# A change to a kernel

A Trainium2 kernel in raw Bass. Each change is traced through the code before it is run; then its result is given, and at the end why.

## The inputs

From the reference program:

~~~python
D_MODEL = 1024
BATCH = 1
SEQ = 256
DEPTH = 2
POOL_WINDOWS = (2, 4, 8, 16)
N_POOL_GROUPS = 4
POOL_GROUP_DIM = 64
POOL_WIDTH = N_POOL_GROUPS * POOL_GROUP_DIM
DIFF_HEADS = 6
DIFF_HEAD_DIM = 64
DIFF_V_DIM = 2 * DIFF_HEAD_DIM
DIFF_QK = 2 * DIFF_HEADS * DIFF_HEAD_DIM
DIFF_WIDTH = DIFF_HEADS * DIFF_V_DIM
DIFF_QBLOCK = 128
CONV_CH = 256
CONV_WIDTH = 31
MOBA_HEADS = 6
MOBA_HEAD_DIM = 128
MOBA_WIDTH = MOBA_HEADS * MOBA_HEAD_DIM
MOBA_BLOCK = 256
MOBA_TOPK = 3
MOBA_QCHUNK = 16
MIX_WIDTH = POOL_WIDTH + DIFF_WIDTH
AB_IN = POOL_WIDTH + 2 * DIFF_QK + DIFF_WIDTH
CD_IN = 2 * CONV_CH + 3 * MOBA_WIDTH
D_FF = -(-8 * D_MODEL // (3 * 256)) * 256
N_AB = (DEPTH + 1) // 2
N_CD = DEPTH // 2
EPS = 1e-6
NEG = -1e30
kernel_name = "hybrid_pool_diffattn_conformer_moba_trunk"
_drawn_inputs = setup_inputs
def setup_inputs(seed: int = 0) -> dict:
    key = jax.random.key(seed)
    ks = jax.random.split(key, 20)
    f32 = jnp.float32
    def nrm(k, shape, s):
        return jax.random.normal(k, shape, f32) * s
    return {
        "x": nrm(ks[0], (BATCH, SEQ, D_MODEL), 1.0),
        "norm_mix_g": 1.0 + nrm(ks[1], (DEPTH, D_MODEL), 0.02),
        "norm_ffn_g": 1.0 + nrm(ks[2], (DEPTH, D_MODEL), 0.02),
        "norm_final_g": 1.0 + nrm(ks[3], (D_MODEL,), 0.02),
        "ab_w_in": nrm(ks[4], (N_AB, D_MODEL, AB_IN), D_MODEL ** -0.5),
        "ab_w_out": nrm(ks[5], (N_AB, MIX_WIDTH, D_MODEL), MIX_WIDTH ** -0.5),
        "pool_w": nrm(ks[6], (N_AB, N_POOL_GROUPS, POOL_GROUP_DIM, POOL_GROUP_DIM), POOL_GROUP_DIM ** -0.5),
        "pool_scale": 1.0 + nrm(ks[7], (N_AB, POOL_WIDTH), 0.02),
        "diff_lambda": nrm(ks[8], (N_AB, 4, DIFF_HEAD_DIM), 0.1),
        "diff_subln_g": 1.0 + nrm(ks[9], (N_AB, DIFF_V_DIM), 0.02),
        "cd_w_in": nrm(ks[10], (N_CD, D_MODEL, CD_IN), D_MODEL ** -0.5),
        "cd_w_out": nrm(ks[11], (N_CD, MIX_WIDTH, D_MODEL), MIX_WIDTH ** -0.5),
        "conv_w": nrm(ks[12], (N_CD, CONV_WIDTH, CONV_CH), CONV_WIDTH ** -0.5),
        "conv_b": nrm(ks[13], (N_CD, CONV_CH), 0.02),
        "conv_ln_g": 1.0 + nrm(ks[14], (N_CD, CONV_CH), 0.02),
        "conv_ln_b": nrm(ks[15], (N_CD, CONV_CH), 0.02),
        "ffn_w_gate": nrm(ks[16], (DEPTH, D_MODEL, D_FF), D_MODEL ** -0.5),
        "ffn_w_up": nrm(ks[17], (DEPTH, D_MODEL, D_FF), D_MODEL ** -0.5),
        "ffn_w_down": nrm(ks[18], (DEPTH, D_FF, D_MODEL), D_FF ** -0.5),
    }
def setup_inputs(seed=0):
    import zlib
    import numpy as np
    out = dict(_drawn_inputs(seed))
    spreads = {}
    factors = {'norm_ffn_g': 3.253,
     'norm_final_g': 3.013,
     'pool_scale': 7.182,
     'diff_subln_g': 3.933,
     'conv_b': 5.781,
     'conv_ln_g': 8.0,
     'conv_ln_b': 8.0}
    for name, (base, spread) in spreads.items():
        noise = np.random.default_rng([zlib.crc32(name.encode()), seed]).standard_normal(out[name].shape)
        drawn = base * np.exp(spread * noise) if base else spread * noise
        out[name] = __import__('jax').numpy.asarray(drawn.astype(out[name].dtype))
    for name, factor in factors.items():
        out[name] = (out[name] * factor).astype(out[name].dtype)
    return out
~~~

## The kernel

This version passes the check below. Parts that the changes do not touch are left out, as marked.

~~~python
import math
from contextlib import ExitStack
import concourse.bass as bass
from concourse import mybir
F32 = mybir.dt.float32
F32R = mybir.dt.float32r
BF16 = mybir.dt.bfloat16
ALU = mybir.AluOpType
ACT = mybir.ActivationFunctionType
AX_X = mybir.AxisListType.X
P = 128
HALVES = 2
# ... lines 13 to 29 left out
NCH = 11
SEVEN_AT = ((5,), (5,))
SPARE = RAW_SLOTS
def places():
    loads, preps, place = [], [], {}
# ... lines 35 to 43 left out
        place[key] = len(preps)
# ... lines 45 to 50 left out
    for l in range(2):
# ... lines 52 to 57 left out
        for i in range(NCH):
            if i in SEVEN_AT[l]:
# ... lines 60 to 62 left out
                b11 = load(("block", l, i, 0), x)
                b12 = load(("block", l, i + 1, 0), y)
                b22 = load(("block", l, i + 1, 1), z)
                b21 = load(("block", l, i, 1), SPARE)
# ... lines 67 to 72 left out
                down = load(("down", l, i - 1), SPARE)
# ... lines 74 to 99 left out
def trunk(nc, x, x_cols, norm_mix_g, norm_ffn_g, norm_final_g, params_in, slabs, out):
    SEQ, D = x.shape
    KC = D // P
# ... lines 103 to 111 left out
    loads, preps, place = places()
# ... lines 113 to 119 left out
    def up_slab(l, i):
        return place["up", l, i, 0]
    def down_slab(l, i):
        return place["down", l, i]
    def seven_no(l, i):
        return len(SEVEN_AT[0]) * l + SEVEN_AT[l].index(i)
    def in_seven(l, i):
        return i in SEVEN_AT[l] or i - 1 in SEVEN_AT[l]
    ctx = ExitStack()
    with ctx:
# ... lines 130 to 176 left out
        forms = spare[:, :].rearrange("p (h k t) -> p h k t", h=HALVES, k=KC)
        bank = ctx.enter_context(nc.psum_tensor("bank", [P, 8, 512], F32))
# ... lines 179 to 193 left out
        xT_hi, xT_lo = (xT[:, :, s, :, :].rearrange("p k n t -> p n k t") for s in range(2))
        act_sb = work[:, 0:4, :].rearrange("p (n b) k -> p n (b k)", b=2)
        gate_up = work[:, 4:12, :].rearrange("p (n m b) k -> p n m (b k)", n=2, m=2)
# ... lines 197 to 228 left out
        low_copied = sem("low_copied")
        norm_kept = sem("norm_kept")
# ... lines 231 to 239 left out
        slab_used = sem("slab_used")
# ... lines 241 to 253 left out
        xt_hi = sem("xt_hi")
        xt_lo = sem("xt_lo")
# ... lines 256 to 288 left out
        up_done = sem("up_done")
        tanh_done = sem("tanh_done")
        gated = sem("gated")
        act_ready = sem("act_ready")
        act_t = sem("act_t")
        summed = sem("summed")
# ... lines 295 to 300 left out
        def pow_no(kind, a, b=0):
            return POWS.index((kind, a, b)) + 1
        def slot(s):
            return s % SLOTS
        def raw_of(r, c=slice(0, SLAB)):
            return spare[:, c] if r == SPARE else raw[:, r, c]
        def norm_no(st, half=0, b=0):
            return 4 * (st - 1) + 2 * half + b
        SEVEN_HALF, SEVEN_CHUNK, SEVEN_TURN_BANK = (0, 1, 1, 0), (0, 1, 0, 1), (7, 4, 6, 7)
        EDGE = (0, 1)
        LAST_ACT = (2, (NCH - 1) % 2)
        TURNED = [2 * j + half for j in EDGE for half in range(HALVES)]
        def up_no(l, i):
            return (len(EDGE) + 2) * l + EDGE.index(i) + 1
        def last_up_no(q):
            return len(EDGE) + q + 1
        def turn_no(l, n):
            return len(TURNED) * l + 4 * (len(SEVEN_AT[0]) if l else 0) + TURNED.index(n) + 1
        def seven_turn_no(l, i, j):
            return len(TURNED) * (l + 1) + 4 * seven_no(l, i) + j + 1
        def sum_no(l, n):
            i, q = divmod(n, 2)
            return (2 * (NCH - len(EDGE)) - 4 * len(SEVEN_AT[0])) * l \
                + 2 * (i - len(EDGE) - 2 * sum(a < i for a in SEVEN_AT[l])) + q + 1
# ... lines 325 to 328 left out
        def _(sp):
            def load(n):
                key, r, free = loads[n]
                for what, count in free or ():
                    sp.wait_ge({"lo": lo_ready, "forms": forms_ready, "sum": block_sum}[what], count)
# ... lines 334 to 350 left out
            def load_gain(st):
                g = [norm_ffn_g[0:1, :], norm_mix_g[1:2, :], norm_ffn_g[1:2, :], norm_final_g][st - 1]
                if st > 1:
                    sp.wait_ge(normed, norm_no(st))
# ... lines 355 to 375 left out
            for b in range(2):
                c = slice(b * HALFD, (b + 1) * HALFD)
                sp.wait_ge((normed, last_scaled)[b], (norm_no(4) + 1, 1)[b])
                sp.dma_start(out[0:P, c], h[:, 0, c]).then_inc(out_stored, 16)
            sp.wait_ge(normed, norm_no(4) + 2)
            sp.dma_start(out[P:2 * P, 3 * D // 4:], h[:, 1, 3 * D // 4:]).then_inc(out_stored, 16)
            sp.wait_ge(normed, norm_no(4) + 3)
# ... lines 383 to 419 left out
        def _(act):
            A = nc.scalar.activation
            def split_hi(s):
                r, made = preps[s]
                if FIRST_SLABS <= s < PARTED:
                    part_his(s)
                act.wait_ge(raw_loaded[r], made)
                if s >= SLOTS:
                    act.wait_ge(slab_used, s - SLOTS + 1)
                c = slice((FIRST_PARTS * 512 if s < FIRST_SLABS else SLAB // 2) if s < PARTED else 0, SLAB)
                A(w_hi[:, s % SLOTS, c], raw_of(r, c), ACT.Copy).then_inc(hi_ready, 1)
            def split_sum_hi(l, i, m):
                s = place[("t1", "t3", "t2", "t4")[m], l, i]
                act.wait_ge(block_sum, 4 * seven_no(l, i) + m + 1)
                act.wait_ge(slab_used, s - SLOTS + 1)
                A(w_hi[:, s % SLOTS, :], raw_of(preps[s][0]), ACT.Copy).then_inc(hi_ready, 1)
            def part_his(s, p=0):
                act.wait_ge(first_loaded[FIRST_PARTS * s + p] if s < FIRST_SLABS else half_loaded[s - FIRST_SLABS], 16)
                c = slice(p * 512, (p + 1) * 512) if s < FIRST_SLABS else slice(0, SLAB // 2)
                A(w_hi[:, s, c], raw[:, s % RAW_SLOTS, c], ACT.Copy).then_inc(part_hi, 1)
# ... lines 440 to 503 left out
            def probT_evac(l, j):
                g = 3 * l + j
                for hd in range(1 + l):
                    act.wait_ge(prob_t, 2 * g + hd + 1)
                    A(probT[:, hd, :, :].rearrange("p b q -> p (b q)"), bank[:, PROB_T_BANKS[j][hd], 0:3 * P],
                      ACT.Copy).then_inc(probT_a, 1)
# ... lines 510 to 515 left out
            def y_hi_evac(l, j):
                act.wait_ge(y_t, 3 * l + j + 1)
                A(yT_hi[:, :, 2 + 2 * j:4 + 2 * j, :],
                  bank[:, Y_BANK[l][j], :].rearrange("p (h k t) -> p h k t", h=2, k=2), ACT.Copy).then_inc(y_hi, 1)
            def mix0_act():
# ... lines 521 to 524 left out
                for half in range(HALVES):
                    act.wait_ge(pow_done, pow_no("norm", 0, half))
                    act.wait_ge(slab_used, 2)
                    A(v[:, half, 0:512], bank[:, 4 + half, :], ACT.Copy, scale=rstd[:, half:half + 1])\
                        .then_inc(nat_copied, 1)
                for half in range(HALVES):
                    act.wait_ge(slab_used, 4)
# ... lines 532 to 541 left out
                A(u_in[:, :, UPAD:], bank[:, 6, :].rearrange("p (c t) -> p c t", c=2), ACT.Copy).then_inc(branch_act, 1)
# ... lines 543 to 559 left out
                for c in range(2):
                    A(yT_hi[:, :, c, :], bank[:, POOL_BANK, c * 256:(c + 1) * 256].rearrange("p (h t) -> p h t", h=2),
                      ACT.Copy, scale=chan[:, c, TAPS + 3:TAPS + 4]).then_inc(branch_act, 1)
# ... lines 563 to 571 left out
            def mix1_act():
                m, o, f = mix0[1], out0[1], ffn0[1]
                def gate_tanh(half):
                    act.wait_ge(*((nat_done, 1) if half == 0 else (slab_used, m + 2)))
                    A(tmp_t[:, half, :], bank[:, 4, 256:512], ACT.Tanh, scale=0.5).then_inc(branch_act, 1)
                def v_evac(half):
                    act.wait_ge(*((nat_done, 2) if half == 0 else (slab_used, m + 4)))
                    A(v[:, half, 0:512], bank[:, 5, :], ACT.Copy).then_inc(nat_copied, 1)
                def last_v_evac(half):
                    act.wait_ge(*((nat_done, 3) if half == 0 else (slab_used, m + 5)))
                    A(v[:, half, 512:768], bank[:, 4 + half, 0:256], ACT.Copy).then_inc(nat_copied, 1)
# ... lines 583 to 632 left out
                A(yT_hi[:, :, 0:2, :].rearrange("p h c t -> p c h t"),
                  conv_acc.rearrange("p c (h t) -> p c h t", h=2), ACT.Copy, scale=0.5).then_inc(branch_act, 1)
# ... lines 635 to 641 left out
            def last_scale(half):
# ... lines 643 to 645 left out
                A(h[:, half, c], gained[:, 1 - half, :], ACT.Copy, scale=rstd[:, half:half + 1]).then_inc(last_scaled, 1)
            def ffn_act(l):
                U = 2 * NCH * l
                def tanh(i, half, p):
                    if half == 0:
                        act.wait_ge(up_done, up_no(l, i))
                    else:
                        act.wait_ge(slab_used, up_slab(l, i) + 2)
                    A(tmp_t[:, p, :], bank[:, 4 + p, 0:256], ACT.Tanh, scale=0.5).then_inc(tanh_done, 1)
                def at_hi_evac(n, p, ip, half):
# ... lines 656 to 668 stand in the diff
                split_his(f + 5)
                tanh(0, 1, 0)
                split_his(f + 6, f + 7)
                at_hi_evac(1, 1, 1, 0)
                tanh(1, 1, 1)
                at_hi_evac(2, 0, 0, 1)
                at_hi_evac(3, 1, 1, 1)
                def pair_low(i, q):
                    if l == 0 and i == NCH - 1:
                        act.wait_ge(up_done, last_up_no(q))
                    else:
                        act.wait_ge(slab_used, up_slab(l, i) + q + 1)
                    act.wait_ge(act_ready, U + 2 * i + q - 1)
                    b = 4 + 2 * q
                    A(gate_up[:, q, :, :], bank[:, b:b + 2, SEQ:2 * SEQ], ACT.Copy).then_inc(low_copied, 1)
                def gate_tanh(n, q):
                    act.wait_ge(summed, sum_no(l, n))
                    A(act_sb[:, q, :], gate_up[:, q, 0, :], ACT.Tanh, scale=0.5).then_inc(tanh_done, 1)
                def act_hi(n, q, ip):
# ... lines 688 to 719 stand in the diff
                def seven_copy(a):
                    act.wait_ge(slab_used, place["b11", l, a] + 1)
                    act.wait_ge(act_ready, U + 2 * a - 1)
                    A(sum_a, bank[:, 4, :], ACT.Copy).then_inc(seven_copied, 1)
                def seven_tanh(a, j):
                    act.wait_ge(seven_added, 7 * seven_no(l, a) + (2, 5, 6, 7)[j])
                    if j >= 2:
                        act.wait_ge(gated, U + 2 * a + j - 1)
                    A(seven_tmp[j % 2], seven_out[j][:, 0:256], ACT.Tanh, scale=0.5).then_inc(tanh_done, 1)
                def seven_hi(a, j):
                    act.wait_ge(act_t, seven_turn_no(l, a, j))
                    half, ip = SEVEN_HALF[j], (a + SEVEN_CHUNK[j]) % 2
                    A(actT_hi[:, half, 2 * ip:2 * ip + 2, :].rearrange("p k t -> p (k t)"),
                      bank[:, SEVEN_TURN_BANK[j], 0:256], ACT.Copy).then_inc(at_hi, 1)
                def seven(a):
                    split_sum_hi(l, a, 3)
                    seven_copy(a)
                    split_hi(place["down", l, a - 1])
                    split_hi(place["b22", l, a])
                    seven_tanh(a, 0)
                    split_hi(place["down", l, a])
                    seven_tanh(a, 1)
                    split_hi(up_slab(l, a + 2))
                    seven_tanh(a, 2)
                    seven_hi(a, 0)
                    seven_hi(a, 1)
                    split_hi(up_slab(l, a + 2) + 1)
                    seven_hi(a, 2)
# ... lines 748 to 760 stand in the diff
                pair_low(last, 0)
                gate_tanh(2 * last, 0)
                act_hi(2 * last, 0, LAST_ACT[l])
                pair_low(last, 1)
                if l == 0:
                    split_his(nxt)
                gate_tanh(2 * last + 1, 1)
                act_hi(2 * last + 1, 1, LAST_ACT[l])
                norm_squares(st, 0)
                if l == 0:
                    split_his(nxt + 1)
# ... lines 772 to 779 left out
            act.dma_start(first_cols, x_cols[:, 0:KC + SEQ]).then_inc(cols_loaded[0], 16)
            act.wait_ge(consts, 1)
            A(lam_t[:, 0:1], power[:, 0:1], ACT.Copy)
# ... lines 783 to 795 left out
        def _(dve):
            V = nc.vector
            chain = [0]
            def link(ins):
                chain[0] += 1
                ins.then_inc(dve_chain, 1)
                dve.wait_ge(dve_chain, chain[0])
            def split_lo(s):
                if FIRST_SLABS <= s < PARTED:
                    part_los(s)
                dve.wait_ge(hi_ready, s + 1)
                c = slice((FIRST_PARTS * 512 if s < FIRST_SLABS else SLAB // 2) if s < PARTED else 0, SLAB)
                V.tensor_tensor(w_lo[:, s % SLOTS, c], raw_of(preps[s][0], c),
                                w_hi[:, s % SLOTS, c].bitcast(F32), ALU.subtract).then_inc(lo_ready, 1)
# ... lines 810 to 837 left out
            def norm_rows():
                for half in range(HALVES):
# ... lines 840 to 842 left out
                    V.tensor_scalar(meansq[:, half:half + 1], meansq[:, half:half + 1], sumsq[:, n + 1:n + 2],
                                    1.0 / D, ALU.add, ALU.mult).then_inc(pow_asked, 1)
# ... lines 845 to 849 left out
            def norm_add(st, half):
                for b in range(2):
                    if half and b:
                        dve.wait_ge(slab_used, (ffn0[0], mix0[1], ffn0[1], SLABS)[st - 1])
# ... lines 854 to 856 left out
                    V.tensor_tensor(hp, bank[:, 2 * half + b, :], hp, ALU.add).then_inc(h_added, 1)
# ... lines 858 to 883 left out
            def first_columns():
                dve.wait_ge(acc_done, 12)
                V.tensor_tensor(h[:, 1, 0:HALFD], bank[:, 2, :], h[:, 1, 0:HALFD], ALU.add).then_inc(h_added, 1)
            def last_columns():
                edge = slice(HALFD + 256, 2 * HALFD)
                dve.wait_ge(h_added, 15)
                dve.wait_ge(normed, norm_no(4) + 1)
                V.tensor_tensor(gained[:, 0, :], h[:, 1, 0:HALFD], gain[:, 0:HALFD], ALU.mult).then_inc(gain_used, 1)
                dve.wait_ge(squared, 19)
                V.tensor_scalar(meansq[:, 1:2], sumsq[:, 2:3], EPS, None, ALU.add).then_inc(dve_chain, 1)
                chain[0] += 1
                dve.wait_ge(edge_done, 1)
                V.tensor_tensor(h[:, 1, HALFD:], bank[:, 3, :], h[:, 1, HALFD:], ALU.add).then_inc(h_added, 1)
                dve.wait_ge(slab_used, SLABS)
                dve.wait_ge(h_added, 16)
                V.tensor_tensor(h[:, 1, edge], bank[:, 4, 0:256], h[:, 1, edge], ALU.add).then_inc(h_added, 1)
# ... lines 900 to 909 left out
            def norm_lo(st, half, blocks=(0, 1)):
                for b in blocks:
                    dve.wait_ge(xt_hi, norm_no(st, half, b) + 1)
# ... lines 913 to 1070 left out
            def conv(n):
                for _ in range(n):
# ... lines 1073 to 1081 left out
                    else:
                        dve.wait_ge(conv_step, k - 1)
                        V.scalar_tensor_tensor(conv_acc[:, c, :], src, w, conv_acc[:, c, :],
                                               ALU.mult, ALU.add).then_inc(conv_step, 1)
                    conv_n[0] += 1
            def mix1_dve():
                m, o, f = mix0[1], out0[1], ffn0[1]
                def gated_branch(half):
                    dve.wait_ge(branch_act, 3 + half + 1)
                    V.scalar_tensor_tensor(tmp_a[:, half, :], tmp_t[:, half, :], 1.0, bank[:, 4, 0:256],
                                           ALU.add, ALU.mult).then_inc(branch_dve, 1)
# ... lines 1093 to 1144 left out
                V.tensor_scalar(meansq[:, 2:4], mv[:, :, 1], EPS, None, ALU.add).then_inc(pow_asked, 1)
# ... lines 1146 to 1162 left out
                V.scalar_tensor_tensor(conv_acc[:, :, :], conv_in[:, :, 0:SEQ], 1.0, conv_acc[:, :, :],
                                       ALU.add, ALU.mult).then_inc(branch_dve, 1)
# ... lines 1165 to 1172 left out
            def ffn_dve(l):
                U = 2 * NCH * l
                def activate(n, p):
                    dve.wait_ge(tanh_done, U + n + 1)
                    V.scalar_tensor_tensor(tmp_a[:, p, :], tmp_t[:, p, :], 1.0, bank[:, 4 + p, 0:256],
                                           ALU.add, ALU.mult).then_inc(gated, 1)
                    dve.wait_ge(gated, U + n + 1)
                    V.scalar_tensor_tensor(tmp_a[:, p, :], tmp_a[:, p, :], 0.5, bank[:, 4 + p, 256:512],
                                           ALU.mult, ALU.mult).then_inc(act_ready, 1)
                def at_lo_evac(n, np_, ip, half):
                    dve.wait_ge(at_hi, U + n + 1)
# ... lines 1184 to 1213 left out
                split_los(f + 6, f + 7)
                at_lo_evac(1, 1, 1, 0)
                activate(3, 1)
                at_lo_evac(2, 0, 0, 1)
                at_lo_evac(3, 1, 1, 1)
                def pair_sum(i, q):
                    b = 4 + 2 * q
                    dve.wait_ge(low_copied, sum_no(l, 2 * i + q))
                    V.tensor_tensor(gate_up[:, q, :, :], bank[:, b:b + 2, 0:SEQ], gate_up[:, q, :, :],
                                    ALU.add).then_inc(summed, 1)
                def swiglu(n, q):
                    dve.wait_ge(tanh_done, U + n + 1)
                    V.scalar_tensor_tensor(act_sb[:, q, :], act_sb[:, q, :], 1.0, gate_up[:, q, 0, :],
                                           ALU.add, ALU.mult).then_inc(gated, 1)
                    dve.wait_ge(gated, U + n + 1)
                    V.scalar_tensor_tensor(act_sb[:, q, :], act_sb[:, q, :], 0.5, gate_up[:, q, 1, :],
                                           ALU.mult, ALU.mult).then_inc(act_ready, 1)
                def act_lo(n, q, ip):
# ... lines 1232 to 1246 stand in the diff
                    act_lo(2 * i + 1, 1, p)
# ... lines 1248 to 1254 stand in the diff
                    V.tensor_tensor(a12, a12, a11, ALU.subtract).then_inc(forms_made, 1)
                def split_forms():
                    dve.wait_ge(forms_hi_ready, l + 1)
                    V.tensor_tensor(forms_lo[:, :, :, :], forms[:, :, :, :], forms_hi[:, :, :, :].bitcast(F32),
                                    ALU.subtract).then_inc(forms_ready, 1)
                def block_add(a, m):
                    raws = place["raw", l, a]
                    for r, made in ((raws[0], raws[1]), (raws[2],), (), (raws[3],))[m]:
                        dve.wait_ge(raw_loaded[r], made)
                    x, y, z, e = (raw_of(r) for r, _ in raws)
                    o, p, q = ((x, y, x), (y, z, y), (x, z, x), (x, e, x))[m]
                    V.tensor_tensor(o, p, q, ALU.subtract).then_inc(block_sum, 1)
# ... lines 1267 to 1289 stand in the diff
                                     ("b22", 5, sum_b, sum_b))[m]
                    if m == 0:
                        dve.wait_ge(seven_copied, seven_no(l, a) + 1)
                    if m in (2, 4):
                        dve.wait_ge(seven_added, 7 * seven_no(l, a) + (1, 4)[m // 4])
                    dve.wait_ge(slab_used, place[name, l, a] + 1)
                    V.tensor_tensor(o, bank[:, b, :], i, ALU.add).then_inc(seven_added, 1)
                def seven_gate(a, j):
                    n = U + 2 * a + j + 1
                    both = seven_out[j]
                    dve.wait_ge(tanh_done, n)
                    V.scalar_tensor_tensor(both[:, 0:256], seven_tmp[j % 2], 1.0, both[:, 0:256],
                                           ALU.add, ALU.mult).then_inc(gated, 1)
                    dve.wait_ge(gated, n)
                    V.scalar_tensor_tensor(both[:, 0:256], both[:, 0:256], 0.5, both[:, 256:512],
                                           ALU.mult, ALU.mult).then_inc(act_ready, 1)
                def seven_act_lo(a, j):
                    dve.wait_ge(at_hi, U + 2 * a + j + 1)
                    half, ip = SEVEN_HALF[j], (a + SEVEN_CHUNK[j]) % 2
                    hi, lo = (t[:, half, 2 * ip:2 * ip + 2, :].rearrange("p k t -> p (k t)") for t in (actT_hi, actT_lo))
                    V.tensor_tensor(lo, bank[:, SEVEN_TURN_BANK[j], 0:256], hi.bitcast(F32),
                                    ALU.subtract).then_inc(at_lo, 1)
                def seven(a):
                    seven_lo(a, "t4")
                    split_lo(down_slab(l, a - 1))
                    seven_add(a, 0)
                    seven_add(a, 1)
                    seven_add(a, 2)
                    seven_lo(a, "b22")
                    seven_gate(a, 0)
                    seven_add(a, 3)
                    seven_add(a, 4)
                    split_lo(down_slab(l, a))
                    seven_gate(a, 1)
                    seven_add(a, 5)
                    split_lo(up_slab(l, a + 2))
                    seven_gate(a, 2)
                    seven_act_lo(a, 0)
                    seven_act_lo(a, 1)
                    split_lo(up_slab(l, a + 2) + 1)
                    seven_act_lo(a, 2)
                    seven_add(a, 6)
                    seven_gate(a, 3)
                    split_lo(down_slab(l, a + 1))
# ... lines 1334 to 1346 stand in the diff
                    pair_sum(last, 0)
                    split_lo_half(nxt - 1, 0)
                    swiglu(2 * last, 0)
                    split_lo_half(nxt - 1, 1)
                else:
                    split_los(nxt - 1)
                    pair_sum(last, 0)
                    swiglu(2 * last, 0)
                act_lo(2 * last, 0, LAST_ACT[l])
                pair_sum(last, 1)
                swiglu(2 * last + 1, 1)
                act_lo(2 * last + 1, 1, LAST_ACT[l])
# ... lines 1359 to 1385 left out
        def _(pe):
# ... lines 1387 to 1396 left out
            def unit(s, static, half, b, width=512, slabs=2, release=False, done=None, st=None,
                     midway=None):
                per = KC // slabs
                for k in range(KC):
                    if k == KC // 2 and midway:
                        midway()
                    if st is not None and k % 4 == 0:
                        pe.wait_ge(xt_lo, norm_no(st, half, k // 4) + 1)
# ... lines 1405 to 1409 left out
                    if release and k % per == per - 1:
                        last.then_inc(slab_used, 1)
                if not release:
                    last.then_inc(done, 1)
            def first_unit(s, b0):
# ... lines 1415 to 1421 left out
                for k in range(KC):
# ... lines 1423 to 1431 left out
                    for half in range(HALVES):
                        T.matmul(bank[:, b0 + half, :], xT_lo[:, half, k, :], w1, start=False, stop=False)
                    split_done(part_lo, lo_ready, t, k)
                    for half in range(HALVES):
                        last = T.matmul(bank[:, b0 + half, :], xT_hi[:, half, k, :], w2, start=False, stop=k == KC - 1)
                    if k % 4 == 3:
                        last.then_inc(slab_used, 1)
# ... lines 1439 to 1442 left out
                    last = T.transpose(bank[:, R_BANK, half * P:(half + 1) * P], rb[:, half, :], ident[:, :])
                last.then_inc(rows_t, 1)
            def norm_transposes(st, half, blocks=(0, 1)):
                for b in blocks:
# ... lines 1447 to 1452 stand in the diff
                    last.then_inc(normed_t, 1)
            def qk_tile(j, sub, b, c, ks=range(KC), release=False):
                s = NAT[0] + 2 * j
                for k in ks:
# ... lines 1457 to 1459 left out
                    last = split_product(bank[:, b, c:c + 256], hi, lo, xT_hi[:, :, k, :], xT_lo[:, :, k, :],
                                         k == 0, k == KC - 1)
                    if release and k % 4 == 3:
                        last.then_inc(slab_used, 1)
                return last
            def qk_pair_tile(j, sub):
# ... lines 1466 to 1475 left out
                for k in range(KC):
                    _, lo = w_part(s + k // 4, (k % 4) * 512 + sub * P, P)
                    last = T.matmul(bank[:, b, 0:SEQ], lo, xT_hi[:, :, k, :], start=False, stop=k == KC - 1)
                    if sub == 3 and k % 4 == 3:
                        last.then_inc(slab_used, 1)
# ... lines 1481 to 1584 left out
            def rows_product(s, static, half, b, act_hi, act_lo, first, last_slab, slabs=1):
# ... lines 1586 to 1590 left out
                if half and b:
                    last.then_inc(slab_used, slabs)
# ... lines 1593 to 1721 left out
            def ffn(l):
                U, f = 2 * NCH * l, ffn0[l]
                def up(i, half, n, static, st=None, midway=None):
                    if n >= 2:
                        pe.wait_ge(act_ready, U + n - 1)
                    unit(up_slab(l, i), static, half, 4 + i,
                         release=half == 1, done=up_done, st=st, midway=midway)
                def transposes(n, p):
                    pe.wait_ge(act_ready, U + n + 1)
                    if n >= 2:
                        pe.wait_ge(at_lo, U + n - 1)
# ... lines 1733 to 1736 left out
                def down(i, n, static, half, ip, first=False, final=False, between=None, blocks=(0, 1), slabs=1):
                    pe.wait_ge(at_lo, U + n + 1)
                    for b in blocks:
                        rows_product(down_slab(l, i), static, half, b, actT_hi[:, half, 2 * ip:2 * ip + 2, :],
                                     actT_lo[:, half, 2 * ip:2 * ip + 2, :], first, final, slabs)
                        if b == 0 and between:
                            between()
                st = 2 * l + 1
# ... lines 1745 to 1750 stand in the diff
                up(1, 1, 3, f + 2)
                transposes(2, 0)
                down(0, 0, f + 4, 0, 0, first=True)
                down(0, 2, f + 4, 1, 0, first=True)
                transposes(3, 1)
                def pair(s, static, b, done=None):
                    pe.wait_ge(lo_ready, s + 1)
                    for m in range(2):
# ... lines 1759 to 1761 left out
                        for k in range(KC):
                            _, lo = w_part(static, 2 * k * P + m * P, P)
                            last = T.matmul(bank[:, b + m, 0:SEQ], lo, xT_hi[:, :, k, :], start=False, stop=k == KC - 1)
                    last.then_inc(done or slab_used, 1)
                def chunk(i, p, halves=(0, 1)):
                    s = up_slab(l, i)
                    pe.wait_ge(act_ready, U + 2 * i - 1)
                    pair(s, s, 4)
                    pe.wait_ge(at_lo, U + 2 * i)
                    pair(s + 1, s + 1, 6)
                    for half in halves:
                        down(i - 1, 2 * i - 1, down_slab(l, i - 1), half, 1 - p)
                def product(name, a, b, hi, lo):
# ... lines 1775 to 1779 left out
                    last.then_inc(slab_used, 1)
                def turn(a, j):
                    pe.wait_ge(act_ready, U + 2 * a + j + 1)
                    for k in range(2):
                        last = T.transpose(bank[:, SEVEN_TURN_BANK[j], k * P:(k + 1) * P],
                                           seven_out[j][:, k * P:(k + 1) * P], ident[:, :])
                    last.then_inc(act_t, 1)
                def seven(a):
                    p, c = a % 2, 7 * seven_no(l, a)
                    n = KC // 2
                    (a11, a12), (_, a22) = (tuple((xT_hi[:, h, k:k + n, :], xT_lo[:, h, k:k + n, :]) for k in (0, n))
                                            for h in range(2))
                    (s2, s4), (s3, s1) = (tuple((forms_hi[:, h, k:k + n, :], forms_lo[:, h, k:k + n, :]) for k in (0, n))
                                          for h in range(2))
                    pe.wait_ge(act_ready, U + 2 * a - 1)
                    product("b11", a, 4, *a11)
                    pe.wait_ge(forms_ready, l + 1)
                    product("t1", a, 5, *s1)
                    pe.wait_ge(act_ready, U + 2 * a)
                    product("t2", a, 6, *s2)
                    product("b21", a, 7, *a12)
                    pe.wait_ge(seven_copied, seven_no(l, a) + 1)
                    product("t3", a, 4, *s3)
                    down(a - 1, 2 * a - 1, down_slab(l, a - 1), 0, 1 - p)
                    pe.wait_ge(seven_added, c + 1)
                    product("t4", a, 6, *a22)
                    down(a - 1, 2 * a - 1, down_slab(l, a - 1), 1, 1 - p)
                    turn(a, 0)
                    turn(a, 1)
                    pe.wait_ge(seven_added, c + 5)
                    product("b22", a, 5, *s4)
                    down(a, 2 * a, down_slab(l, a), 0, p, between=lambda: turn(a, 2))
                    down(a, 2 * a + 2, down_slab(l, a), 1, p, between=lambda: turn(a, 3))
                e = NCH - 1
                for i in range(2, e):
                    if i in SEVEN_AT[l]:
                        seven(i)
                    elif not in_seven(l, i):
                        chunk(i, i % 2, (0,) if l == 0 and i == e - 1 else (0, 1))
                def final_by_tiles(half):
                    a_hi, a_lo = (t[:, half, 2 * LAST_ACT[l]:2 * LAST_ACT[l] + 2, :] for t in (actT_hi, actT_lo))
                    pe.wait_ge(lo_ready, down_slab(l, e) + 1)
                    for k in range(2):
                        pe.wait_ge(at_lo, U + 2 * e + 1 + k)
                        for b in range(2):
                            hi, lo = w_part(down_slab(l, e), k * D + b * HALFD, HALFD)
# ... lines 1826 to 1830 left out
                pe.wait_ge(act_ready, U + 2 * e - 1)
                pair(up_slab(l, e), up_slab(l, e), 4, used)
                pe.wait_ge(at_lo, U + 2 * e)
# ... lines 1834 to 1836 left out
                if l == 0:
# ... lines 1838 to 1840 left out
                    down(e, 2 * e + 1, down_slab(l, e), 1, LAST_ACT[l], final=True,
                         between=lambda: norm_transposes(st + 1, 0, (1,)))
                else:
# ... lines 1844 to 1847 left out
                    for c in (0, 256):
# ... lines 1849 to 1852 left out
                        last.then_inc(slab_used if c else edge_done, 1)
# ... lines 1854 to 1859 left out
def kernel(**inputs):
# ... lines 1861 to 1883 left out
    for l in range(2):
# ... lines 1885 to 1894 left out
        gate, up, down = (a[k][l] for k in ("ffn_w_gate", "ffn_w_up", "ffn_w_down"))
# ... lines 1896 to 1917 left out
~~~

## The check

Each version is built for the chip and then run in the instruction-level simulator with its race detector on. The run must end, and the outputs must be finite and agree with the reference within bounds. A version can fail by a data race, a semaphore race, a deadlock, NaN or inf, wrong values, a read of memory that it has not written, or a refusal by the build. The simulator fills memory that was never written with NaN and refuses most reads of bytes that still belong to an earlier tile.

## Change 1, to the kernel above

~~~diff
--- before.py
+++ after.py
@@ -656,13 +656,19 @@
                     act.wait_ge(act_t, turn_no(l, n))
                     A(actT_hi[:, half, 2 * ip:2 * ip + 2, :].rearrange("p k t -> p (k t)"),
                       bank[:, 6 + p, 0:256], ACT.Copy).then_inc(at_hi, 1)
+                def norm_keep(half):
+                    for b in range(2):
+                        A(forms[:, half, 4 * b:4 * b + 4, :], bank[:, 6 + b, :].rearrange("p (k t) -> p k t", k=4),
+                          ACT.Copy).then_inc(norm_kept, 1)
                 f = ffn0[l]
                 norm_squares(2 * l + 1, 0)
                 norm_hi(2 * l + 1, 0)
+                norm_keep(0)
                 split_his(f + 3)
                 norm_squares(2 * l + 1, 1)
                 tanh(0, 0, 0)
                 norm_hi(2 * l + 1, 1)
+                norm_keep(1)
                 split_his(f + 4)
                 tanh(1, 0, 1)
                 at_hi_evac(0, 0, 0, 0)
@@ -688,32 +694,38 @@
                     act.wait_ge(act_ready, U + n + 1)
                     A(actT_hi[:, :, 2 * ip + q, :], act_sb[:, q, :].rearrange("p (h t) -> p h t", h=HALVES),
                       ACT.Copy).then_inc(at_hi, 1)
-                def chunk(i, p):
-                    s = up_slab(l, i) + 3
+                def chunk(i, p, s):
                     pair_low(i, 0)
                     split_hi(s)
                     gate_tanh(2 * i, 0)
                     split_hi(s + 1)
-                    if i == 2 and SEVEN_AT[l]:
-                        forms_split()
                     act_hi(2 * i, 0, p)
                     pair_low(i, 1)
                     split_hi(s + 2)
                     gate_tanh(2 * i + 1, 1)
                     act_hi(2 * i + 1, 1, p)
+                def second_before_seven(i, p):
+                    a = i + 2
+                    pair_low(i, 0)
+                    split_hi(place["down", l, i])
+                    gate_tanh(2 * i, 0)
+                    split_hi(place["b11", l, a])
+                    act_hi(2 * i, 0, p)
+                    pair_low(i, 1)
+                    gate_tanh(2 * i + 1, 1)
+                    split_sum_hi(l, a, 0)
+                    act_hi(2 * i + 1, 1, p)
                 def chunk_before_seven(i, p):
                     a = i + 1
-                    split_hi(place["b11", l, a])
+                    split_sum_hi(l, a, 2)
                     pair_low(i, 0)
-                    split_sum_hi(l, a, 0)
                     gate_tanh(2 * i, 0)
+                    split_hi(place["b21", l, a])
                     act_hi(2 * i, 0, p)
                     pair_low(i, 1)
-                    split_sum_hi(l, a, 2)
+                    split_sum_hi(l, a, 1)
                     gate_tanh(2 * i + 1, 1)
-                    split_hi(place["b21", l, a])
                     act_hi(2 * i + 1, 1, p)
-                    split_sum_hi(l, a, 1)
                 def forms_split():
                     act.wait_ge(forms_made, l + 1)
                     A(forms_hi[:, :, :, :], forms[:, :, :, :], ACT.Copy).then_inc(forms_hi_ready, 1)
@@ -748,13 +760,19 @@
                     seven_tanh(a, 3)
                     split_hi(place["down", l, a + 1])
                     seven_hi(a, 3)
+                if SEVEN_AT[l]:
+                    split_hi(f + 8)
+                    forms_split()
+                    split_hi(f + 9)
                 for i in range(2, NCH - 1):
                     if i + 1 in SEVEN_AT[l]:
                         chunk_before_seven(i, i % 2)
+                    elif i + 2 in SEVEN_AT[l]:
+                        second_before_seven(i, i % 2)
                     elif i in SEVEN_AT[l]:
                         seven(i)
                     elif not in_seven(l, i):
-                        chunk(i, i % 2)
+                        chunk(i, i % 2, up_slab(l, i) + (5 if any(a > i for a in SEVEN_AT[l]) else 3))
                 last = NCH - 1
                 nxt, st = place["end", l], 2 * l + 2
                 split_his(nxt - 1)
@@ -1232,15 +1250,12 @@
                     dve.wait_ge(at_hi, U + n + 1)
                     V.tensor_tensor(actT_lo[:, :, 2 * ip + q, :], act_sb[:, q, :].rearrange("p (h t) -> p h t", h=HALVES),
                                     actT_hi[:, :, 2 * ip + q, :].bitcast(F32), ALU.subtract).then_inc(at_lo, 1)
-                def chunk(i, p):
-                    s = up_slab(l, i) + 3
+                def chunk(i, p, s):
                     pair_sum(i, 0)
                     split_lo(s)
                     swiglu(2 * i, 0)
                     split_lo(s + 1)
                     act_lo(2 * i, 0, p)
-                    if i == 2 and SEVEN_AT[l]:
-                        split_forms()
                     pair_sum(i, 1)
                     split_lo(s + 2)
                     swiglu(2 * i + 1, 1)
@@ -1248,7 +1263,7 @@
                 def make_forms():
                     n = KC // 2
                     a11, a12, a21, a22 = (forms[:, h, k:k + n, :] for h in range(2) for k in (0, n))
-                    link(V.tensor_tensor(forms[:, :, :, :], xT_hi.bitcast(F32), xT_lo.bitcast(F32), ALU.add))
+                    dve.wait_ge(norm_kept, 4 * l + 4)
                     link(V.tensor_tensor(a22, a21, a22, ALU.add))
                     link(V.tensor_tensor(a21, a11, a21, ALU.subtract))
                     link(V.tensor_tensor(a11, a22, a11, ALU.subtract))
@@ -1267,23 +1282,32 @@
                 def seven_lo(a, *names):
                     for name in names:
                         split_lo(place[name, l, a])
+                def second_before_seven(i, p):
+                    a = i + 2
+                    pair_sum(i, 0)
+                    split_lo(down_slab(l, i))
+                    swiglu(2 * i, 0)
+                    seven_lo(a, "b11")
+                    act_lo(2 * i, 0, p)
+                    block_add(a, 0)
+                    pair_sum(i, 1)
+                    block_add(a, 1)
+                    swiglu(2 * i + 1, 1)
+                    seven_lo(a, "t1")
+                    act_lo(2 * i + 1, 1, p)
                 def chunk_before_seven(i, p):
                     a = i + 1
-                    seven_lo(a, "b11")
-                    block_add(a, 0)
+                    block_add(a, 2)
                     pair_sum(i, 0)
-                    block_add(a, 1)
+                    seven_lo(a, "t2")
                     swiglu(2 * i, 0)
-                    seven_lo(a, "t1")
-                    block_add(a, 2)
+                    seven_lo(a, "b21")
                     act_lo(2 * i, 0, p)
+                    block_add(a, 3)
                     pair_sum(i, 1)
-                    seven_lo(a, "t2")
+                    seven_lo(a, "t3")
                     swiglu(2 * i + 1, 1)
-                    seven_lo(a, "b21")
-                    block_add(a, 3)
                     act_lo(2 * i + 1, 1, p)
-                    seven_lo(a, "t3")
                 def seven_add(a, m):
                     name, b, o, i = (("t2", 6, sum_d, sum_a), ("b21", 7, sum_a, sum_a), ("t2", 5, sum_b, sum_d),
                                      ("t3", 4, sum_d, sum_d), ("t3", 5, sum_c, sum_d), ("t4", 6, sum_d, sum_d),
@@ -1334,13 +1358,18 @@
                     seven_act_lo(a, 3)
                 if SEVEN_AT[l]:
                     make_forms()
+                    split_lo(f + 8)
+                    split_forms()
+                    split_lo(f + 9)
                 for i in range(2, NCH - 1):
                     if i + 1 in SEVEN_AT[l]:
                         chunk_before_seven(i, i % 2)
+                    elif i + 2 in SEVEN_AT[l]:
+                        second_before_seven(i, i % 2)
                     elif i in SEVEN_AT[l]:
                         seven(i)
                     elif not in_seven(l, i):
-                        chunk(i, i % 2)
+                        chunk(i, i % 2, up_slab(l, i) + (5 if any(a > i for a in SEVEN_AT[l]) else 3))
                 last = NCH - 1
                 nxt, st = place["end", l], 2 * l + 2
                 if l == 0:
@@ -1447,6 +1476,8 @@
                     pe.wait_ge(normed, norm_no(st, half, b) + 1)
                     if half:
                         pe.wait_ge(xt_lo, norm_no(st, 0, b) + 1)
+                        if st % 2:
+                            pe.wait_ge(norm_kept, 2 * (st - 1) + b + 1)
                     for k in range(4):
                         last = T.transpose(bank[:, 6 + b, k * P:(k + 1) * P], xn[:, (4 * b + k) * P:(4 * b + k + 1) * P],
                                            ident[:, :])
@@ -1745,6 +1776,7 @@
                 up(0, 0, 0, f, st=st)
                 up(1, 0, 1, f + 2, midway=lambda: norm_transposes(st, 1))
                 pe.wait_ge(xt_lo, norm_no(st) + 3)
+                pe.wait_ge(norm_kept, 4 * l + 4)
                 transposes(0, 0)
                 up(0, 1, 2, f, st=st)
                 transposes(1, 1)
~~~

### Trace

1. Hunks in order.
 - ACT: `norm_keep(half)` copies banks 6 and 7 into `forms`, increments `norm_kept`, and is called after each `norm_hi`.
 - ACT: `chunk` takes `s`. `second_before_seven` is new and `chunk_before_seven` is reordered. f+8, `forms_split` and f+9 move ahead of the loop.
 - DVE: the same reorder. `make_forms` waits on `norm_kept` instead of adding `xT_hi` and `xT_lo`. `block_add` calls move.
 - PE: `norm_transposes` waits on `norm_kept` for odd `st` and half 1. `ffn` waits for `4 * l + 4` before `transposes(0, 0)`.

2. Names. `norm_kept = sem("norm_kept")` is already declared. `forms` is a view of `spare` with axes p, h, k, t. `bank[:, 6 + b, :]` holds k = 4b..4b+3 by 128 tokens, so each copy moves 4 x 128 = 512 elements into `forms[:, half, 4*b:4*b+4, :]`. The layout is right. ACT may read PSUM and write SBUF. The source is the value from which hi and lo are split, so the sum and the copy agree.

3. Counts of `norm_kept`. Each layer adds 4. For st=1, half 1, PE waits for 1 and 2; for st=3 it waits for 5 and 6. These are exactly the copies of half 0, block b. The wait for 4 or 8 covers half 1 before `transposes(0, 0)` overwrites bank 6. All increments come from ACT in its own order, so no wait can be met by the wrong one.

4. Can these waits deadlock? `midway` in `up(1, 0, ...)` needs `norm_keep(0)`, which ACT issues before `split_his(f + 3)` and after `norm_hi(0)`. Those transposes were issued earlier. The wait for 4 needs `tanh(0, 0, 0)`, which needs `up_done` from `up(0, 0, 0)`, then `norm_hi(1)`, whose transposes are the midway ones. `up(1, 0)` finishes on lo of f+3, prepared earlier. No cycle arises.

5. Slab order, since `hi_ready` is counted. From the old `chunk(2)`, `up_slab(2)+3` = f+8, with f+5, f+6, f+7 already split. Thus up 2 = f+5, f+6 and down 1 = f+7; f+8, f+9 are up 3, f+10 down 2, f+11, f+12 up 4, f+13 down 3. The old tail was b11, t1, t2, b21, t3, so f+14..f+18. The new sequence is f+8, f+9 before the loop; `chunk(2)` with +5 gives f+10, f+11, f+12; i=3 gives f+13, b11, t1; i=4 gives t2, b21, t3; `seven` then starts with t4. DVE has the identical order. For i=7, 8, 9 no a > i exists, so +3 stays, after `seven(5)` split up 7 and down 6. Order is preserved.

6. Do the earlier splits starve on `slab_used`? `SLOTS` is not printed. The passing prologue needs at least 4: `up(1, 0)` reads f+2, f+3 while f, f+1 are unreleased for half 1. With 4:
 - f+9 needs f+6, given by `pair(f+5)`, which waits for `act_ready` U+3.
 - f+10 needs f+7, given by `pair(f+6)`, whose `at_lo` U+4 is already reached.
 - f+11 needs f+8, from down 1.
 - f+12 needs f+9, from `pair(f+8)` after `swiglu(4)`, which precedes it.
 - t1 (f+15), ahead of `act_hi(7)`, needs f+12, from `pair(f+11)` after act_ready U+7.
 - t2 (f+16) needs f+13 after `act_lo(7)`.
 - t3 (f+18) needs f+15, from b11 after `swiglu(8)`.
 - t4 needs f+16, from t1, whose forms are ready.
 Each is released by work already enabled.

7. Block sums. x = b11, y = b12, z = b22, e = b21. DVE splits lo of b11 (after ACT's hi read) before `block_add(0)` overwrites x with t1. `block_add(1)` changes y only. Lo of t1 precedes `block_add(2)`. Lo of t2 precedes `block_add(3)`, which reads e after b21's lo. `block_sum` still counts 0, 1, 2, 3, and `split_sum_hi` waits for m+1. A same-engine read after write on x is closed through `hi_ready`, since ACT's read had waited for the sum.

8. Raw loads. Does `block_add(1)` at i=3 wait for a load that waits on DVE? The predecessors visible in prep order end at f+13, all already lo-split. The free lists are left out, so exact slots cannot be checked. The b21 load into `SPARE` waits on something in omitted lines; the "forms" entry is met sooner than before.

9. ACT and DVE against each other at i=3: `gate_tanh(7)` needs `pair_sum(3, 1)`, after `block_add(0)`; `split_sum_hi(0)` needs `block_sum`, already issued; `swiglu(7)` needs the tanh; lo of t1 needs its hi. At i=2, ACT's `forms_split` needs `forms_made`, which DVE gives before its own `split_lo(f + 8)`. All advance.

10. `forms` storage. In layer 1, ACT overwrites `spare`, last holding down 4. Its lo was read by DVE in `seven(5)` of layer 0, before many DVE increments on which ACT later waited. `make_forms` waits for all four ACT writes, then links each in-place step but the last, which increments `forms_made`. Other aliases of `spare` are not printed.

11. PSUM reads. `norm_keep` reads bank 6+b while DVE's `norm_lo` may be reading the same bank: `norm_lo` waits only for `xt_hi`, and ACT does not wait for `xt_lo`. The page "PSUM — Partial Sum Buffer" in the Trainium skill says that ACT and VectorE reads of one bank and quadrant at once also raise a collision on silicon. ACT first does `norm_hi` of block 1, so the overlap for block 0 is short, and block 1 too has only a one-instruction gap. No order closes it. Both are reads, so no value depends on order; whether the race detector reports a pair without a write is not stated by the printed check. PE's overwrite is ordered against both readers, by `xt_lo` and `norm_kept`.

12. Weighing. Slab order, counts, sums and progress hold. The riskiest access is the `norm_keep` read of banks 6 and 7: against the next PE write it is closed by `pe.wait_ge(norm_kept, 2 * (st - 1) + b + 1)`, and against DVE's read it stays open. If anything fails, a bank conflict there comes first. The forecast is a pass, with that reservation.

Verdict before the run: it passes the check (chance of passing: 77 in 100).

### Result

The version failed with a data race.

~~~text
PsumBankConflict: PSUM bank conflict (core 0): Activation READ(bank) and the earlier DVE READ(bank) both use PSUM bank 6, partitions 0-31, and nothing orders them: the earlier instruction is DVE instruction #142 and engine Activation is only synchronized with DVE instructions through #140.
Prior Instruction I-1614 : DVE TensorTensor wait:S[xt_hi]>=1 out=[dt.float32r@xT_set+256:[[4096, 128], [512, 4], [1, 128]]] in=[dt.float32@bank_set+3072:[[4096, 128], [1, 512]], dt.float32@xT_set:[[4096, 128], [512, 4], [1, 128]]] op=AluOpType.subtract  update:S[xt_lo]++1
Current Instruction I-664 : ACT Activation out=[dt.float32@spare_set:[[2048, 128], [1, 512]]] in=[dt.float32@bank_set+3072:[[4096, 128], [1, 512]], 0, 1, 0] func=ActivationFunctionType.Copy  update:S[norm_kept]++1
~~~

## Trying a fix

Step 11 found it: Activation I-664 (`norm_keep`) and DVE I-1614 (`norm_lo`) read bank 6, with Activation synchronized only through DVE #140, not #142. An order is needed; `norm_lo` awaiting each block's `norm_kept` supplies it for both halves and layers, since ACT's copies wait for nothing new.

~~~diff
--- before.py
+++ after.py
@@ -929,4 +929,6 @@
                 for b in blocks:
                     dve.wait_ge(xt_hi, norm_no(st, half, b) + 1)
+                    if st % 2:
+                        dve.wait_ge(norm_kept, 2 * (st - 1) + 2 * half + b + 1)
                     hi, lo = (t[:, half, 4 * b:4 * b + 4, :] for t in (xT_hi, xT_lo))
                     V.tensor_tensor(lo, bank[:, 6 + b, :].rearrange("p (k t) -> p k t", k=4), hi.bitcast(F32),
~~~

For st 1 and 3 the counts run 1 to 4 and 5 to 8, one per copy, so each DVE read of banks 6 and 7 follows the matching copy. A deadlock would need `norm_hi` of block 1 to await later DVE work; in the reported case the message's #140 before #142 speaks against it. The left-out aliases of `spare` and the forms buffers, and the raw-slot frees, could still hide a second fault, so a pass is likely but not sure. Chance of passing: 76 in 100.

The patched version passed the check.

The run confirms that the wait on `norm_kept` orders each `norm_lo` read behind its copy, without deadlock; the patched version was not run on a chip. It cures the fault in both halves and layers. The missing order of the two reads was the fault itself. Its price is that each `norm_lo` read now starts only after ACT's matching copy, which stands behind the `norm_hi` call in ACT's order. A wait on `xt_lo` in `norm_keep` is another place, but DVE's left-out order bears on it.

## Why change 1 failed

Rule, from the PSUM page of the Trainium skill: two engines may not access one bank and quadrant at once, reads against reads included. On silicon, an overlap would be expected to raise `PSUM_COLLISION` and mostly return wrong data (not run for this kernel). Before the change `make_forms` added `xT_hi` and `xT_lo` in SBUF, so ACT had no second read of these banks for `forms`.

The trace in hindsight. Step 11 reached the exact pair and wrote "No order closes it". It then discounted the finding with "whether the race detector reports a pair without a write is not stated by the printed check" and "Both are reads, so no value depends on order".

The second claim contradicts the page the step itself cites: colliding readers mostly get wrong data. The first is true of the printed check, but it only left the question open and was no ground for a pass. The message then showed that the detector reports such a pair.

"The overlap for block 0 is short" was no defence either, since a missing order does not depend on timing; the reported pair was on block 0. Step 12 then ranked an unclosed hazard as a mere reservation and forecast a pass.

The counts in steps 3, 5 and 6 hold on recount, those of step 6 for at least 4 slots, since `SLOTS` is not printed. Step 9 places `forms_split` at i=2, but the diff moved it ahead of the loop; the order that the step relies on there, `make_forms` before `split_lo(f + 8)`, holds. The patched version passed, so no second fault showed behind the first.

To carry over. When a change adds a PSUM access on one engine, find the waits that order it against every access by another engine to the same bank and quadrant, reads included. An unordered ScalarE and VectorE read pair there is already the fault.
